# A change to a kernel

A Trainium2 kernel in raw Bass. Each change is traced through the code before it is run; then its result is given, and at the end why.

## The inputs

From the reference program:

~~~python
D_MODEL = 1024
BATCH = 1
SEQ = 512
DEPTH = 2
N_MIXERS = 2
MIX_WIDTH = D_MODEL
X_WIDTH = D_MODEL // 4
N_X_HEADS = 4
X_HEAD_DIM = X_WIDTH // N_X_HEADS
SEQ_MIX_WIDTH = MIX_WIDTH - X_WIDTH
LIN_HEAD_DIM = 128
N_LIN_HEADS = SEQ_MIX_WIDTH // LIN_HEAD_DIM
CONV_WIDTH = 4
CHUNK = 64
SB_HEAD_DIM = 64
N_SB_HEADS = SEQ_MIX_WIDTH // SB_HEAD_DIM
SB_BLOCK = 128
N_MEM = 256
D_FF = 4 * D_MODEL
EPS = 1e-6
N_A_LAYERS = (DEPTH + 1) // 2
N_B_LAYERS = DEPTH // 2
IN_A = 4 * SEQ_MIX_WIDTH + 2 * N_LIN_HEADS + X_WIDTH
IN_B = 3 * SEQ_MIX_WIDTH + X_WIDTH
DEPTH_2 = 1
HG_HEADS = 8
HG_DK = 128
HG_DV = D_MODEL // HG_HEADS
HG_KW = HG_HEADS * HG_DK
HG_VW = HG_HEADS * HG_DV
HG_CHUNK = 32
CONV_WIDTH_2 = D_MODEL
CONV_K = 31
IN_SIZES = (HG_KW, HG_KW, HG_VW, HG_VW, CONV_WIDTH_2, CONV_WIDTH_2, D_MODEL, D_MODEL)
IN_SPLITS = tuple(int(s) for s in np.cumsum(IN_SIZES)[:-1])
N_IN = sum(IN_SIZES)
PEER_HEADS = 8
PEER_NKEYS = 128
PEER_EXPERTS = PEER_NKEYS * PEER_NKEYS
def setup_inputs(seed=0):
    out = dict(first_inputs(seed))
    for name, value in second_inputs(seed + 1).items():
        if name != "x":
            out[name + "_2"] = value
    return out
def setup_inputs(seed=0):
    import zlib
    import numpy as np
    out = dict(_drawn_inputs(seed))
    spreads = {}
    factors = {'mem_norm': 3.521,
     'dt_bias_a': 8.0,
     'ada_b_2': 7.698,
     'norm1_g_2': 8.0,
     'lb_logits_2': 3.765,
     'hg_norm_g_2': 8.0,
     'conv_b_2': 64.0,
     'conv_ln_g_2': 64.0,
     'conv_ln_b_2': 64.0,
     'norm2_g_2': 40.023,
     'final_g_2': 7.812}
    for name, (base, spread) in spreads.items():
        noise = np.random.default_rng([zlib.crc32(name.encode()), seed]).standard_normal(out[name].shape)
        drawn = base * np.exp(spread * noise) if base else spread * noise
        out[name] = jnp.asarray(drawn.astype(out[name].dtype))
    for name, factor in factors.items():
        out[name] = (out[name] * factor).astype(out[name].dtype)
    return out
~~~

## The kernel

This version passes the check below. Parts that the changes do not touch are left out, as marked.

~~~python
from contextlib import ExitStack
import concourse.bass as bass
from concourse import mybir
F32 = mybir.dt.float32
F32R = mybir.dt.float32r
U32 = mybir.dt.uint32
ALU = mybir.AluOpType
ACT = mybir.ActivationFunctionType
AX_X = mybir.AxisListType.X
P = 128
SEQ = 512
D = 1024
DT = D // P
# ... lines 14 to 18 left out
XD = XW // XH
# ... lines 20 to 24 left out
CONV_A = 4
# ... lines 26 to 32 left out
PH = 8
NKEY = 128
TOPK = 16
HP = 2 * PH
RING = 4
UNIT_K = 8
UNIT_N = 256
# ... lines 40 to 48 left out
LAG = 3
# ... lines 50 to 55 left out
WIDE_FOUR = 48
OUT_SLOTS = 6
class Tile:
    def __init__(self, sem, n, bank, use):
        self.sem, self.n, self.bank, self.use = sem, n, bank, use
class Unit:
# ... lines 62 to 68 stand in the diff
        def sb(name, shape, dt=F32):
            return ctx.enter_context(nc.sbuf_tensor(name, shape, dt))
        def sem(name):
            return ctx.enter_context(nc.semaphore(name))
        ring = sb("weight_ring", [P, RING, UNIT_K * UNIT_N])
        X = sb("residual", [P, DT, SEQ])
        with nc.sbuf_tensor("split_normed", [P, DT, SEQ], F32R) as split_H:
            pass
        H = sb("normed", [P, DT, SEQ])
        with nc.sbuf_tensor("split_branch", [P, DT, SEQ], F32R) as split_Y:
            pass
        Y = sb("branch", [P, DT, SEQ])
        ARENA = 24960
        with nc.sbuf_tensor("split_arena", [P, ARENA], F32R) as split_arena:
            pass
        arena = sb("arena", [P, ARENA])
        ident = sb("ident", [P, P])
        ones = sb("ones", [P, P])
# ... lines 87 to 100 left out
        ada = sb("ada", [P, 6, DT])
        c_col = sb("silu_c", [P, DT])
        lb = sb("lower_bound", [P, 2, DT])
        eps = sb("eps", [P, 1])
# ... lines 105 to 108 left out
        rstd = sb("rstd", [P, 2, SEQ])
        small6 = sb("head_scalars", [LH, 2])
        psum = [ctx.enter_context(nc.psum_tensor(f"bank{i}", [P, 512], F32)) for i in range(8)]
        voff = {}
        at = 0
# ... lines 114 to 119 left out
        def region(off, tiles, width=SEQ):
            return arena[:, off:off + tiles * width].rearrange("p (t n) -> p t n", n=width)
        landed = [sem(f"weights_landed{i}") for i in range(RING)]
        half_done = sem("half_unit_done")
        row_done = sem("row_summed")
        psum_full = sem("psum_full")
        bank_out = [sem(f"bank_read{i}") for i in range(8)]
# ... lines 127 to 131 left out
        dve_chain = sem("dve_step")
        pool_chain = sem("pool_step")
        count = {"aux": 0, "unit": 0}
        uses = [0] * 8
        units = []
        def aux(bank):
            count["aux"] += 1
# ... lines 139 to 147 stand in the diff
        def half_tile(u, half, bank):
            uses[bank] += 1
            return Tile(half_done, 2 * u.u + half + 1, bank, uses[bank])
# ... lines 151 to 164 left out
        def close_ada():
            first = ada_tiles[-1].end if ada_tiles else 0
# ... lines 167 to 169 left out
        def column_units(w, first, n, ada=False):
# ... lines 171 to 179 left out
        norms = [aux(4)]
# ... lines 181 to 211 left out
        def split_units(us, high=False):
# ... lines 213 to 233 left out
                    m["units"], m["up_tiles"], m["down_tiles"] = uu + du, ut, dt
# ... lines 235 to 265 left out
        GH = 3
# ... lines 267 to 371 left out
        hg[HH - 1]["o"] = aux(7)
        hg[HH - 1]["sum"] = aux(5)
# ... lines 374 to 405 stand in the diff
        gain_at = 84
        x_turn_at = {max(BLK_GRP * n + 46, 86): n for n in range(TT)}
# ... lines 408 to 431 left out
        A_SMALL = (6 * LH + XT) * SEQ
# ... lines 433 to 453 left out
        def split_region(off, tiles, width=SEQ):
# ... lines 455 to 464 left out
        MIX_ORDER = list(range(MT, DT)) + list(range(MT))
# ... lines 466 to 507 left out
        def wide_w(n):
            n -= wide_units[0].split
            at = F2 + 2048 * (n % 2) if n >= WIDE_FOUR or n % 4 < 2 else A2 + 3 * DT * SEQ + 2048 * (n % 2)
            return split_arena[:, at:at + 1024], split_arena[:, at + 1024:at + 2048]
        y_split = split_Y[:, :, :].rearrange("p a n -> p (a n)")
        def out_w(n):
# ... lines 514 to 516 left out
            at = A2 + 2 * DT * SEQ + 2048 * (n % 2) if n % OUT_SLOTS < 2 else F2 + 2048 * (n % 2)
            return split_arena[:, at:at + 1024], split_arena[:, at + 1024:at + 2048]
        mod_gain = sb("modulated_gain", [P, 2, DT])
        pq_f = region(0, HP)
        key_rows = [m[:, :, :, :].rearrange("p a t n -> p (a t n)").rearrange("p (i d) -> p i d", d=P) for m in (memk, memv)]
# ... lines 522 to 524 left out
        keys_t, score_s = ring[:, 2, :], ring[:, 3, :]
        work_a, work_b = [memk[:, i, :, :].rearrange("p t n -> p (t n)") for i in range(2)]
        h_tok = Y[:, :, :].rearrange("p a n -> p (a n)").rearrange("p (t d) -> p t d", d=D)
# ... lines 528 to 532 left out
        pos_u = tk[:, 3 * HP * TOPK + NE:3 * HP * TOPK + 2 * NE].bitcast(U32).rearrange("p (h k) -> p h k", k=TOPK)
        rs = rstd[:, :, :].rearrange("p a n -> p (a n)")
# ... lines 535 to 537 left out
        experts = [rs[:, (6 + i) * NE:(7 + i) * NE].bitcast(U32) for i in range(2)]
        iota16 = sb("iota16", [P, TOPK])
        iota_i = sb("iota16_int", [P, TOPK], mybir.dt.int32)
        dots = sb("dots", [P, 4, GROUP])
        row_act = sb("row_gelu", [P, 4, GROUP])
        x_tok = memv[:, :, :, :].rearrange("p l t w -> p (l t w)")
        branch_gain, out_gain = h_flat[:, 2 * D:3 * D], h_flat[:, 3 * D:4 * D]
        square_sum, square_bias, tok_rstd = soft[:, 0, 0:2], soft[:, 1, 0:1], soft[:, 2, 0:1]
        diag = [sb("row_diagonals", [P, GROUP, P]), level_mask[:, 0:GROUP, :]]
        gate_sum = sb("gate_sum", [P, 2, PH])
        sq_ready = sem("square_ready")
        sq_used = sem("square_summed")
        sq_total = sem("squares_added")
        rstd_ready = sem("rstd_ready")
        norm_out = sem("normed_ready")
# ... lines 553 to 612 left out
        zgb_back = sem("branch_gate_landed")
        zg_back = sem("output_gate_landed")
# ... lines 615 to 620 stand in the diff
        row_landed = [sem(f"row_landed{i}") for i in range(len(row_slots))]
        diag_ready = sem("diagonals_ready")
# ... lines 623 to 627 left out
        def full(eng, t):
            eng.wait_ge(t.sem, t.n)
        def have(eng, t):
            eng.wait_ge(bank_out[t.bank], t.use)
        def free(pe, t):
            if t.use > 1:
                pe.wait_ge(bank_out[t.bank], t.use - 1)
        class Chain:
            def __init__(self, eng, s):
                self.eng, self.s, self.n = eng, s, 0
            def mark(self, ins):
                self.n += 1
                ins.then_inc(self.s, 1)
                return self.n
            def link(self, ins):
                self.eng.wait_ge(self.s, self.mark(ins))
            def wait(self, n):
                self.eng.wait_ge(self.s, n)
# ... lines 646 to 653 left out
        def blk(ap, n):
            return ap[:, n * P:(n + 1) * P]
# ... lines 656 to 664 left out
        for name, _ in VROWS:
# ... lines 666 to 675 left out
        slot_of, held, fill = [], [], []
# ... lines 677 to 694 left out
        def _(sp):
            sp.dma_start(x_rows, a["x"].rearrange("o (t p) d -> p (o t) d", p=P)).then_inc(s_x, 16)
            sp.dma_start(mem_rows, a["mem"].rearrange("o (t p) d -> p (o t) d", p=P)).then_inc(s_mem, 16)
            def load(u):
                if u.before and u.before.split is not None:
                    sp.wait_ge(split_ready, u.before.split + 2)
                elif u.before:
                    sp.wait_ge(half_done, 2 * (u.before.u + 1))
                sp.dma_start(ring[:, u.slot, 0:u.src.shape[1] * u.cols].rearrange("p (k n) -> p k n", n=u.cols),
                             u.src).then_inc(landed[u.slot], 16)
            def load_mlp(l):
                up, down = k_major(a["w_up"][l]), k_major(a["w_down"][l])
                with sp.Fori(0, QUARTERS) as i:
                    for j, u in enumerate(mlps[l]["units"]):
                        src = (up[:, :, bass.ds(i * (4 * UNIT_N) + j * UNIT_N, UNIT_N)] if j < 4 else
# ... lines 710 to 721 left out
            sp.wait_ge(half_done, 2 * (wide_units[-1].u + 1))
            for s_ in spilled:
                sp.wait_ge(s_, 16 * (3 * DT // SPILL))
            sp.dma_start(yb_f, gates_dram[0:DT].rearrange("k p n -> p k n")).then_inc(zgb_back, 16)
            sp.dma_start(H[:, :, :], gates_dram[2 * DT:3 * DT].rearrange("k p n -> p k n")).then_inc(zg_back, 16)
            for h in range(HH):
                sp.wait_ge(h_kd, h + 1)
                sp.dma_start(zga_f[:, h, :], gates_dram[DT + h]).then_inc(zga_back, 16)
                if h % 2:
                    load(ya_units[h // 2])
            sp.wait_ge(mix_ready, LH + HH)
            for i, rows in enumerate(key_rows):
                sp.dma_start(rows, a["peer_keys_2"].rearrange("o h s n d -> n (o h s) d")[:, PH * i:PH * (i + 1), :]).then_inc(
# ... lines 735 to 741 stand in the diff
                    sp.wait_ge(out_ready, 2 * n + x + 1)
                    sp.dma_start(out[0, n * P:(n + 1) * P, 512 * x:512 * (x + 1)], h_tok[:, n, 512 * x:512 * (x + 1)]).then_inc(
                        stored, 16)
            sp.wait_ge(stored, 32 * TT)
        @block.gpsimd
        def _(pool):
# ... lines 748 to 840 left out
            for i, (u, h) in enumerate((u, h) for u in ya_units + wo_units for h in range(2)):
                t = hg[HH - 1]["o"]
                place = ((h_tail, HH // 2 * (i + 1)) if i < 2 else (bank_out[t.bank], t.use) if i < 4 else
                         (half_done, 2 * (yb_units[-1].u + 1)) if i < OUT_SLOTS else
                         (half_done, 2 * ya_units[0].u + i + 1 - OUT_SLOTS))
                split_half(u, h, out_w, ((landed[u.slot], 16 * u.load), place), u.own + h + 1)
            for r in range(NROW):
                n, c = divmod(r, NE)
                for g, (h, _) in enumerate(parts[n]):
                    if c == h * TOPK:
                        pool.wait_ge(id_ready, searched[n, g])
# ... lines 852 to 858 stand in the diff
        @block.tensor
        def _(pe):
            nrm = [0]
            def norm_sum(t, width=SEQ, sq=None):
                i = nrm[0]
                nrm[0] += 1
                free(pe, t)
                for k in range(DT):
                    pe.wait_ge(sq_ready, DT * i + k + 1)
                    m = pe.matmul(psum[t.bank][:, 0:width], ones[:], sqb[:, k % 2, 0:width] if sq is None else sq[:, k, :],
                                  start=k == 0, stop=k == DT - 1)
                    if k == DT - 1:
                        m.then_inc(psum_full, 1)
                    elif sq is None:
                        m.then_inc(sq_used, 1)
            sums = [0]
            def total_sum(t, sq):
                i = nrm[0]
                nrm[0] += 1
                sums[0] += 1
                free(pe, t)
                pe.wait_ge(sq_total, sums[0])
                pe.matmul(psum[t.bank][:], ones[:], sq[:, 0, :], start=True, stop=False)
# ... lines 882 to 888 stand in the diff
                    for h in range(2):
                        product(u, h, tiles[2 * j + h], rhs, width, ready if j == 0 and h == 0 else None)
                    modulation(u.then)
            def product(u, h, t, rhs, width=SEQ, ready=None):
# ... lines 893 to 897 left out
                m.then_inc(half_done, 1)
            def modulation(u):
# ... lines 900 to 905 left out
                pe.wait_ge(mod_sum, u.ada + 1)
# ... lines 907 to 909 left out
            pre = [0]
            def normed(k):
                pe.wait_ge(norm_out, DT * pre[0] + k + 1)
            def turn(t, parts):
                free(pe, t)
                at = 0
                for src in parts:
                    r, c = src.shape
                    m = pe.transpose(psum[t.bank][0:c, at:at + r], src, ident[0:r, 0:r])
                    at += r
                m.then_inc(psum_full, 1)
# ... lines 921 to 990 left out
                split_first(m["units"], mlp_w, m["up_tiles"][0:3], each(in_hi), each(in_lo),
                            lambda k: pe.wait_ge(in_split, IN_MLP[l] + k + 1))
# ... lines 993 to 1342 left out
            for us, tiles, hi, lo, base in ((ya_units, ya_tiles, split_H, mixed_lo, IN_MIXED),
                                            (wo_units, wo_tiles, merged_hi, merged_lo, IN_MERGED)):
                hi, lo = each(hi), each(lo)
                split_first(us, out_w, tiles[0:2], hi, lo, lambda k: pe.wait_ge(in_split, base + k + 1))
                for j, t in enumerate(tiles):
                    if j >= 2:
                        u, h = us[j // 2], j % 2
# ... lines 1350 to 1371 stand in the diff
                if i % BLK_GRP == 0:
                    for t in row_sums[n]:
                        free(pe, t)
                for j in range(GROUP):
                    r = GROUP * i + j
                    for t, c in zip(row_sums[n], (0, 512)):
# ... lines 1378 to 1423 stand in the diff
                    key_scores(*score_at[i])
                if i == gain_at:
                    for x, t in enumerate(gain_turns):
                        free(pe, t)
                        for j in range(4):
                            k = 4 * (x % 2) + j
                            col = ada[:, 5, k:k + 1] if x < 2 else vcol("final_g_2", k)
                            m = pe.matmul(blk(psum[t.bank], j), col.to_broadcast([P, P]), ident[:], start=True, stop=True)
                        m.then_inc(psum_full, 1)
# ... lines 1433 to 1437 left out
        def _(act):
            ch = Chain(act, act_chain)
            for dst, src in row_parts:
                act.dma_start(dst, src).then_inc(s_vec, 16)
            act.dma_start(small6[:, 0:1], a["dt_bias_a"].rearrange("o h -> h o")).then_inc(s_small, 16)
            act.dma_start(small6[:, 1:2], a["a_log_a"].rearrange("o h -> h o")).then_inc(s_small, 16)
            nrm = [0]
            def log_exp_table():
                act.preload_act_table_set("natural_log_exp_and_others")
            def norm_scale(t, src, ready, width=SEQ, sq=None):
                for k in range(DT):
                    ready(act, k)
                    if k >= 2 and sq is None:
                        act.wait_ge(sq_used, (DT - 1) * nrm[0] + k - 1)
                    act.activation(sqb[:, k % 2, 0:width] if sq is None else sq[:, k, :], src[:, k, :],
                                   ACT.Square).then_inc(sq_ready, 1)
                if sq is None:
                    nrm[0] += 1
                norm_factor(t, width)
            def norm_factor(t, width=SEQ, scale=1.0 / D, i=0):
                full(act, t)
                act.activation(rstd[:, i, 0:width], psum[t.bank][:, 0:width], ACT.Ln, bias=eps[:, 0:1],
                               scale=scale).then_inc(bank_out[t.bank], 1)
# ... lines 1461 to 1484 left out
            def take(t, dst, func=ACT.Copy, width=SEQ, rows=slice(0, P)):
                full(act, t)
                act.activation(dst, psum[t.bank][rows, 0:width], func).then_inc(bank_out[t.bank], 1)
# ... lines 1488 to 1783 left out
            def head_rms(h):
# ... lines 1785 to 1788 left out
                act.activation(head_rstd[h % 2], psum[t.bank][:], ACT.Ln, bias=eps[:, 0:1],
                               scale=1.0 / P).then_inc(bank_out[t.bank], 1)
# ... lines 1791 to 1795 left out
            for h in range(HH):
# ... lines 1797 to 1812 left out
                act.activation(h_eb, hb_f[:, h, :], ACT.Exp).then_inc(h_tail, 1)
# ... lines 1814 to 1820 left out
            take(hg[HH - 1]["o"], hq_f[:, HH - 1, :])
            head_square(HH - 1)
            mixed_high(HH - 2)
            head_rms(HH - 1)
            mixed_high(HH - 1)
# ... lines 1826 to 1834 stand in the diff
            def gate_exp(n, g):
                es = entries(n, g)
# ... lines 1837 to 1846 stand in the diff
                full(act, t)
                act.activation(score_s[:, 2 * P * head:2 * P * (head + heads)], psum[t.bank][:, 0:2 * P * heads],
                               ACT.Copy).then_inc(bank_out[t.bank], 1)
            def token_factor(n):
                act.wait_ge(tok_sum, 2 * n + 1)
                ch.link(act.activation(x_tok[:, 0:512], h_tok[:, n, 0:512], ACT.Square, accum_out=square_sum[:, 0:1]))
                ch.mark(act.activation(square_bias, square_sum[:, 0:1], ACT.Identity, scale=1.0 / D, bias=eps[:, 0:1]))
                act.wait_ge(tok_sum, 2 * n + 2)
# ... lines 1855 to 1880 stand in the diff
                if i in exp_after:
                    gate_exp(*exp_after[i])
                if i - LAG in score_at:
                    n, g = score_at[i - LAG]
                    head, heads = parts[n][g]
                    if n:
                        act.wait_ge(id_ready, max(searched[n - 1, x] for x, (h, _) in enumerate(parts[n - 1]) if h < head + heads))
# ... lines 1888 to 1900 left out
        def _(dve):
            ch = Chain(dve, dve_chain)
            nrm = [0]
            upd = [0]
            def take(t, dst, width=SEQ, rows=slice(0, P)):
                full(dve, t)
                dve.tensor_copy(dst, psum[t.bank][rows, 0:width]).then_inc(bank_out[t.bank], 1)
            def normalize(src, dst, gain, width=SEQ, i=0):
                nrm[0] += 1
                dve.wait_ge(rstd_ready, nrm[0])
                for k in range(DT):
                    dve.scalar_tensor_tensor(dst[:, k, :], src[:, k, :], gain(k), rstd[:, i, 0:width], ALU.mult,
                                             ALU.mult).then_inc(norm_out, 1)
            def normalize_split(gain, hi, lo, base):
                nrm[0] += 1
                dve.wait_ge(rstd_ready, nrm[0])
                for k in range(DT + 1):
                    if k < DT:
                        dve.scalar_tensor_tensor(H[:, k, :], X[:, k, :], gain(k), rstd[:, 0, :], ALU.mult,
                                                 ALU.mult).then_inc(norm_out, 1)
                    if k:
                        dve.wait_ge(in_high, base + k)
# ... lines 1923 to 1934 stand in the diff
            def squares_done(n=1):
                sq_seen[0] += DT * n
            def add_branch(gain):
                nrm[0] += 1
                dve.wait_ge(rstd_ready, nrm[0])
                marks = []
                for k in range(DT + 1):
# ... lines 1942 to 1944 left out
                    if k:
                        ch.wait(marks[k - 1])
                        dve.tensor_tensor(X[:, k - 1, :], X[:, k - 1, :], Y[:, k - 1, :], ALU.add).then_inc(x_ready, 1)
            def mixed_low(l, k):
                at = MIX_ORDER.index(k)
                dve.wait_ge(in_high, IN_OUT[l] + at + 1)
                dve.tensor_tensor(low_in[k], mixed_in[k], f32(high_in[l][k]), ALU.subtract).then_inc(in_split, 1)
            def sum_modulation(u):
                if u.layer:
                    dve.wait_ge(landed[u.slot], 16 * u.load)
# ... lines 1955 to 1966 left out
            def add_branch_split(post, pre, hi, lo, base):
                nrm[0] += 1
                dve.wait_ge(rstd_ready, nrm[0])
                marks = []
# ... lines 1971 to 2399 left out
            for k, t in enumerate(ya_tiles):
# ... lines 2401 to 2405 left out
                part = sqb[:, k % 2, :]
                dve.tensor_tensor(part, psum[t.bank][:], zga_f[:, k, :], ALU.mult).then_inc(bank_out[t.bank], 1)
                have(dve, t)
                dve.tensor_tensor(part, part, yb_f[:, k, :], ALU.add).then_inc(merged, 1)
                if k:
# ... lines 2411 to 2434 stand in the diff
            def best16(groups, val, idx, src, left):
                for lo in (0, 8):
                    cur = src if lo == 0 else left
                    for i in range(groups):
                        ch.mark(dve.max(val[:, i, lo:lo + 8], cur[:, i, :]))
# ... lines 2440 to 2442 left out
                    for i in range(groups):
                        ch.wait(m - groups + 1 + i)
# ... lines 2445 to 2447 left out
                    ch.wait(ch.n)
                    if groups > 2 and lo == 0:
                        yield
            def search(n, g):
                head, nh = parts[n][g]
                halves = slice(2 * head, 2 * (head + nh))
                heads = slice(head, head + nh)
                es = slice(head * TOPK, (head + nh) * TOPK)
                ne = nh * TOPK
                sums = work_b[:, 0:nh * TOPK * TOPK]
                have(dve, peer_scores[n][g])
                yield from best16(2 * nh, top_v[:, halves, :], top_i[:, halves, :], s3[:, halves, :], left_keys)
                ch.link(dve.tensor_copy(top_f[:, halves, :], top_i[:, halves, :]))
                pair = top_v[:, halves, :].rearrange("p (h s) k -> p h s k", s=2)
                grid = [P, nh, TOPK, TOPK]
                yield
                ch.link(dve.tensor_tensor(sums.rearrange("p (h x y) -> p h x y", x=TOPK, y=TOPK),
                                          pair[:, :, 0, :].unsqueeze(3).to_broadcast(grid),
                                          pair[:, :, 1, :].unsqueeze(2).to_broadcast(grid), ALU.add))
                yield from best16(nh, best[:, heads, :], pos_u[:, heads, :], sums.rearrange("p (h c) -> p h c", c=TOPK * TOPK),
                                  left_sums)
                yield
                pos2 = pos_u[:, heads, :].rearrange("p h k -> p (h k)")
                ids = top_f[:, halves, :].rearrange("p (h s) k -> p h s k", s=2)
                hit = sums.rearrange("p (e x) -> p e x", x=TOPK)
                hit4 = sums.rearrange("p (h k x) -> p h k x", k=TOPK, x=TOPK)
                for side, dst in ((0, e_first), (1, e_second)):
                    ch.link(dve.tensor_scalar(part_u[:, es], pos2, 4 if side == 0 else 15, None,
                                              ALU.logical_shift_right if side == 0 else ALU.bitwise_and))
                    ch.link(dve.tensor_copy(part_f[:, es], part_u[:, es]))
                    ch.link(dve.tensor_tensor(hit, bc_mid(iota16[:], ne), bc_last(part_f[:, es], TOPK), ALU.is_equal))
                    ch.link(dve.tensor_tensor(hit4, hit4, ids[:, :, side, :].unsqueeze(2).to_broadcast(grid), ALU.mult))
                    ch.link(dve.tensor_reduce(dst[:, es], hit, AX_X, ALU.add))
                    yield
                ch.link(dve.scalar_tensor_tensor(e_first[:, es], e_first[:, es], float(NKEY), e_second[:, es], ALU.mult,
                                                 ALU.add))
                dve.tensor_copy(experts[n % 2][:, es], e_first[:, es]).then_inc(id_ready, 1)
                dve.tensor_tensor(gates[n % 2][:, es].rearrange("p (h k) -> p h k", k=TOPK), best[:, heads, :],
                                  best[:, heads, 0:1].to_broadcast([P, nh, TOPK]), ALU.subtract).then_inc(soft_in, 1)
            def normalize_gates(n, g):
                head, nh = parts[n][g]
                heads = slice(head, head + nh)
# ... lines 2490 to 2494 left out
            def add_rows(n):
# ... lines 2496 to 2498 left out
                for x, t in enumerate(row_sums[n]):
                    cols = slice(512 * x, 512 * (x + 1))
                    full(dve, t)
                    dve.tensor_tensor(h_tok[:, n, cols], psum[t.bank][:], branch_gain[:, cols], ALU.mult).then_inc(
                        bank_out[t.bank], 1)
                    have(dve, t)
                    dve.tensor_tensor(h_tok[:, n, cols], h_tok[:, n, cols], x_tok[:, cols], ALU.add).then_inc(tok_sum, 1)
            def finish_rows(n):
                dve.wait_ge(tok_scale, n + 1)
                for x in range(2):
                    cols = slice(512 * x, 512 * (x + 1))
                    dve.scalar_tensor_tensor(h_tok[:, n, cols], h_tok[:, n, cols], tok_rstd, out_gain[:, cols], ALU.mult,
                                             ALU.mult).then_inc(out_ready, 1)
            def diagonals(i):
                n, c = divmod(GROUP * i, NE)
                dve.wait_ge(gelu_ready, i + 1)
                if i >= 2:
                    dve.wait_ge(row_done, GROUP * (i - 1))
# ... lines 2517 to 2525 stand in the diff
            for i in range(NGRP):
                for j in range(GROUP):
                    r = GROUP * i + j
                    row = row_slots[slot_of[r]][:, 0:D]
                    if r % NE == 0:
                        for t in tok_turns[r // NE]:
                            have(dve, t)
                    dve.wait_ge(row_landed[slot_of[r]], 16 * fill[r])
# ... lines 2534 to 2570 left out
~~~

## The check

Each version is built for the chip and then run in the instruction-level simulator with its race detector on. The run must end, and the outputs must be finite and agree with the reference within bounds. A version can fail by a data race, a semaphore race, a deadlock, NaN or inf, wrong values, a read of memory that it has not written, or a refusal by the build. The simulator fills memory that was never written with NaN and refuses most reads of bytes that still belong to an earlier tile.

## Change 1, to the kernel above

~~~diff
--- before.py
+++ after.py
@@ -62,7 +62,7 @@
     def __init__(self, u, src, cols, slot, load, before):
         self.u, self.src, self.cols = u, src, cols
         self.slot, self.load, self.before = slot, load, before
-        self.then, self.split, self.own, self.high = None, None, None, None
+        self.then, self.split, self.own, self.high, self.space = None, None, None, None, None
 def build(nc, a, out):
     ctx = ExitStack()
     with ctx:
@@ -139,9 +139,10 @@
             uses[bank] += 1
             return Tile(psum_full, count["aux"], bank, uses[bank])
         slot_units = [[] for _ in range(RING)]
-        def unit(src, cols=UNIT_N, slots=RING):
-            held = slot_units[len(units) % slots]
-            u = Unit(len(units), src, cols, len(units) % slots, len(held) + 1, held[-1] if held else None)
+        def unit(src, cols=UNIT_N, slot=None):
+            slot = len(units) % RING if slot is None else slot
+            held = slot_units[slot]
+            u = Unit(len(units), src, cols, slot, len(held) + 1, held[-1] if held else None)
             held.append(u)
             units.append(u)
             return u
@@ -374,32 +375,67 @@
         ya_units, ya_tiles = column_units(a["w_a_2"][0], 0, D // UNIT_N)
         wo_units, wo_tiles = column_units(a["w_out_2"][0], 0, D // UNIT_N)
         split_units(ya_units + wo_units)
-        norms.append(aux(4))
-        FIRST = PH // 2
-        key_turn = [aux(4 + i) for i in range(HP // 4)]
         wq = k_major(a["peer_wq_2"][0])
-        def query_units():
-            return [unit(wq[:, :, UNIT_N * j:UNIT_N * (j + 1)], slots=2) for j in range(PH)]
+        key_turn = [aux(4)]
+        last_norm = [aux(2), aux(3)]
+        def query_unit(j, slot, space=None):
+            u = (unit(wq[:, :, UNIT_N * j:UNIT_N * (j + 1)], slot=slot) if space is None else
+                 Unit(len(units), wq[:, :, UNIT_N * j:UNIT_N * (j + 1)], UNIT_N, slot, 1, None))
+            if space is not None:
+                u.space = space
+                units.append(u)
+            return u
+        def same_unit(u):
+            v = Unit(len(units), None, u.cols, u.slot, u.load, None)
+            units.append(v)
+            return v
+        def reload_unit(j, slot, before):
+            u = query_unit(j, slot)
+            u.before = before
+            return u
         parts = [[(0, 1), (1, 1)] + [(h, 2) for h in range(2, PH, 2)]] + [[(h, 2) for h in range(0, PH, 2)]] * (TT - 1)
         searched = {}
         for n in range(TT):
             for g in range(len(parts[n])):
                 searched[n, g] = len(searched) + 1
-        first_units, first_tiles = query_units(), []
+        FIRST = PH // 2
+        row_space = HP * SEQ + 6 * 2 * D
+        early_space = [arena[:, row_space + i * 2 * D:row_space + (i + 1) * 2 * D] for i in range(2)]
+        first_units, first_tiles = [], []
         tok_turns = [[] for _ in range(TT)]
         peer_scores = [[] for _ in range(TT)]
-        for j, b in enumerate((0, 1, 6, 7)):
-            first_tiles.append(half_tile(first_units[j], 1, b))
-        tok_turns[0].append(aux(2))
+        for j in range(2):
+            first_units.append(query_unit(j, j))
+        for j in range(2, FIRST):
+            first_units.append(query_unit(j, j - 2, early_space[j - 2]))
+        first_tiles.append([half_tile(first_units[0], h, h) for h in range(2)])
+        key_turn.append(aux(5))
         peer_scores[0].append(aux(4))
-        tok_turns[0].append(aux(3))
-        peer_scores[0] += [aux(5), aux(4)]
+        key_turn += [aux(6), aux(7)]
+        tok_turns[0] += [aux(2), aux(3)]
+        first_tiles.append([half_tile(first_units[1], 1, 6)])
+        first_tiles.append([half_tile(first_units[2], 1, 7)])
+        peer_scores[0].append(aux(5))
+        first_tiles.append([half_tile(first_units[3], 1, 6)])
+        peer_scores[0].append(aux(4))
+        rest_units = [None] * PH
+        rest_tiles = [None] * PH
+        def rest(j, u):
+            rest_units[j] = u
+            rest_tiles[j] = [half_tile(u, h, 7 - h) for h in range(2)]
+        for j in range(2):
+            rest(j, same_unit(first_units[j]))
         for j in range(FIRST, PH):
-            first_tiles.append(half_tile(first_units[j], 1, 2 + j % 2))
-        rest_units = query_units()
-        rest_tiles = [half_tile(u, h, 6 + h) for u in rest_units for h in range(2)]
-        first_at = {1 + 2 * y: y for y in range(2 * (PH - FIRST))}
-        query_at = {17 + 2 * y: y for y in range(2 * HP)}
+            first_units.append(reload_unit(j, j % 2, rest_units[j % 2] if j < FIRST + 2 else first_units[j - 2]))
+            first_tiles.append([half_tile(first_units[j], 1, 2 + j % 2)])
+        for j in (PH - 2, PH - 1):
+            rest(j, same_unit(first_units[j]))
+        for j in range(2, PH - 2):
+            rest(j, reload_unit(j, j % 2, rest_units[j - 2 if j >= FIRST else PH - 2 + j % 2]))
+        rest_order = [PH - 2, PH - 1] + list(range(2, PH - 2))
+        first_at = {i: y for y, i in enumerate((4, 5, 7, 8, 10, 12, 13, 15))}
+        query_at = {17 + 2 * y: (rest_order[y // 4], y % 4) for y in range(4 * len(rest_order))}
+        query_at.update({y: (1, y) for y in range(4)})
         turn_at = {20 + 4 * (2 * (n - 1) + i): (n, i) for n in range(1, TT) for i in range(2)}
         score_at = {BLK_GRP * (n - 1) + 16 * g + 35: (n, g) for n in range(1, TT) for g in range(len(parts[n]))}
         score_at.update({11: (0, 3), 19: (0, 4)})
@@ -615,6 +651,9 @@
         zga_back = sem("mixer_gate_landed")
         key_ready = sem("hgrn_key_ready")
         s_keys = sem("keys_landed")
+        early_landed = [sem(f"early_query_landed{i}") for i in range(2)]
+        block_ready = sem("first_block_ready")
+        scaled_ready = sem("query_input_scaled")
         id_ready = sem("expert_ids_ready")
         soft_in = sem("gate_logits_ready")
         soft_out = sem("gate_exp_ready")
@@ -735,7 +774,12 @@
                     s_keys, 16)
             for u in wo_units:
                 load(u)
-            for u in first_units + rest_units:
+            for u in first_units[0:2]:
+                load(u)
+            sp.wait_ge(half_done, 2 * (wo_units[-1].u + 1))
+            for u, landed_early in zip(first_units[2:FIRST], early_landed):
+                sp.dma_start(u.space.rearrange("p (k n) -> p k n", n=UNIT_N), u.src).then_inc(landed_early, 16)
+            for u in first_units[FIRST:] + rest_units[2:PH - 2]:
                 load(u)
             for n in range(TT):
                 for x in range(2):
@@ -852,7 +896,9 @@
                 if held[r] is not None:
                     pool.wait_ge(row_done, held[r] + 1)
                 elif slot_of[r] >= 8:
-                    pool.wait_ge(half_done, 2 * (rest_units[-1].u + 1))
+                    pool.wait_ge(half_done, 2 * (rest_units[PH - 3].u + 1))
+                elif slot_of[r] >= 6:
+                    pool.wait_ge(half_done, 2 * (first_units[slot_of[r] - 4].u + 1))
                 pool.indirect_dma_start(row_slots[slot_of[r]], None, a["peer_uv"],
                                         bass.IndirectOffsetOnAxis(ap=experts[n % 2][:, c:c + 1], axis=0)
                                         ).then_inc(row_landed[slot_of[r]], 16)
@@ -882,7 +928,7 @@
                 pe.wait_ge(sq_ready, DT * (i + 1))
                 pe.matmul(psum[t.bank][:], ones[:], sq[:, DT - 1, :], start=False, stop=True).then_inc(psum_full, 1)
             def block_of(u, k, c, n=P):
-                return ring[:, u.slot, k * u.cols + c:k * u.cols + c + n]
+                return (ring[:, u.slot, :] if u.space is None else u.space)[:, k * u.cols + c:k * u.cols + c + n]
             def project(us, tiles, rhs, width=SEQ, ready=None):
                 for j, u in enumerate(us):
                     pe.wait_ge(landed[u.slot], 16 * u.load)
@@ -1350,22 +1396,31 @@
                         pe.wait_ge(split_ready, u.split + h + 1)
                         free(pe, t)
                         split_product(u, h, out_w, t, hi, lo)
-            total_sum(norms[4], H)
+            def keys_turn(i):
+                turn(key_turn[i], [key_rows[i // 2][:, 4 * (i % 2) + j, :] for j in range(4)])
             pe.wait_ge(s_keys, 32)
-            for i, t in enumerate(key_turn):
-                turn(t, [key_rows[i // 2][:, 4 * (i % 2) + j, :] for j in range(4)])
+            keys_turn(0)
+            sums[0] += 1
+            pe.wait_ge(sq_total, sums[0])
+            for i, (t, cols) in enumerate(zip(last_norm, (slice(0, P), slice(P, SEQ)))):
+                free(pe, t)
+                pe.matmul(psum[t.bank][:, cols], ones[:], H[:, 0, cols], start=True, stop=False)
+                pe.wait_ge(sq_ready, DT * nrm[0] + DT - 1)
+                pe.matmul(psum[t.bank][:, cols], ones[:], H[:, DT - 2, cols], start=False, stop=False)
+                pe.wait_ge(sq_ready, DT * nrm[0] + DT + i)
+                pe.matmul(psum[t.bank][:, cols], ones[:], H[:, DT - 1, cols], start=False, stop=True).then_inc(psum_full, 1)
             def key_scores(n, g):
                 t = peer_scores[n][g]
                 head, heads = parts[n][g]
                 free(pe, t)
-                for x in rest_tiles[2 * head:2 * (head + heads)] if n else first_tiles[head:head + heads]:
-                    have(pe, x)
+                for j in range(head, head + heads):
+                    for x in rest_tiles[j] if n else first_tiles[j]:
+                        have(pe, x)
+                    have(pe, key_turn[j // 2])
                 for j in range(2 * heads):
                     m = pe.matmul(blk(psum[t.bank], j), blk(pq_f[:, 2 * head + j, :], n), blk(keys_t, 2 * head + j),
                                   start=True, stop=True)
                 m.then_inc(psum_full, 1)
-            for t in key_turn:
-                have(pe, t)
             def sum_rows(i):
                 n = i // BLK_GRP
                 pe.wait_ge(diag_ready, GROUP * (i + 1))
@@ -1378,46 +1433,64 @@
                         m = pe.matmul(psum[t.bank][:], diag[i % 2][:, j, :], row_slots[slot_of[r]][:, D + c:D + c + 512],
                                       start=r % NE == 0, stop=r % NE == NE - 1)
                     m.then_inc(row_done, 1)
-            def query_piece(y):
-                x, part = divmod(y, 2)
-                u, h, t = rest_units[x // 2], x % 2, rest_tiles[x]
+            def query_piece(j, y):
+                h, part = divmod(y, 2)
+                u, t = rest_units[j], rest_tiles[j][h]
                 if part == 0:
-                    pe.wait_ge(landed[u.slot], 16 * u.load)
+                    if h == 0:
+                        pe.wait_ge(landed[u.slot], 16 * u.load)
                     free(pe, t)
                 for k in range(part * DT // 2, (part + 1) * DT // 2):
-                    if x == 0:
+                    if j == 0 and h == 0:
                         normed(k)
                     m = pe.matmul(psum[t.bank][:, P:], block_of(u, k, h * P), H[:, k, P:], start=k == 0, stop=k == DT - 1)
                 if part:
                     m.then_inc(half_done, 1)
             def first_half(j, h):
-                u, t = first_units[j], first_tiles[j]
+                u, t = first_units[j], first_tiles[j][0]
                 if h == 0:
-                    pe.wait_ge(landed[u.slot], 16 * u.load)
+                    if u.space is None:
+                        pe.wait_ge(landed[u.slot], 16 * u.load)
+                    else:
+                        pe.wait_ge(early_landed[j - 2], 16)
                     free(pe, t)
                 for k in range(DT):
-                    if j == 0 and h == 0:
-                        normed(k)
                     m = pe.matmul(blk(psum[t.bank], h), block_of(u, k, h * P), H[:, k, 0:P], start=k == 0, stop=k == DT - 1)
                 m.then_inc(half_done, 1)
+            def first_head():
+                u = first_units[0]
+                pe.wait_ge(landed[u.slot], 16 * u.load)
+                for t in first_tiles[0]:
+                    free(pe, t)
+                for k in range(DT):
+                    normed(k)
+                    for h, t in enumerate(first_tiles[0]):
+                        m = pe.matmul(blk(psum[t.bank], 0), block_of(u, k, h * P), H[:, k, 0:P], start=k == 0, stop=k == DT - 1)
+                        if k == DT - 1:
+                            m.then_inc(half_done, 1)
             def token_turn(n, x):
                 turn(tok_turns[n][x], [blk(H[:, 4 * x + j, :], n) for j in range(4)])
-            for j in range(FIRST):
+            first_head()
+            pre[0] += 1
+            keys_turn(1)
+            key_scores(0, 0)
+            for i in range(2, len(key_turn)):
+                keys_turn(i)
+            for x in range(2):
+                token_turn(0, x)
+            for j in range(1, FIRST):
                 for h in range(2):
                     first_half(j, h)
-                if j == 0:
-                    token_turn(0, 0)
-                    key_scores(0, 0)
-                    token_turn(0, 1)
-                elif j > 1:
+                if j > 1:
                     key_scores(0, j - 1)
-            pre[0] += 1
+            for y in range(4):
+                query_piece(0, y)
             for i in range(NGRP):
                 sum_rows(i)
                 if i in first_at:
                     first_half(FIRST + first_at[i] // 2, first_at[i] % 2)
                 if i in query_at:
-                    query_piece(query_at[i])
+                    query_piece(*query_at[i])
                 if i in turn_at:
                     token_turn(*turn_at[i])
                 if i in score_at:
@@ -1826,9 +1899,28 @@
             for k in range(DT):
                 act.wait_ge(merged, k + 1)
                 act.activation(merged_hi[:, k, :], sqb[:, k % 2, :], ACT.Copy).then_inc(in_high, 1)
-            norm_scale(norms[4], X, lambda eng, k: have(eng, wo_tiles[k]), sq=H)
-            for i, t in enumerate(key_turn):
-                take(t, keys_t[:, 512 * i:512 * (i + 1)])
+            first, others = slice(0, P), slice(P, SEQ)
+            for k in range(DT):
+                if k < DT - 1:
+                    have(act, wo_tiles[k])
+                    act.activation(H[:, k, :], X[:, k, :], ACT.Square).then_inc(sq_ready, 1)
+                else:
+                    act.wait_ge(block_ready, 1)
+                    act.activation(H[:, k, first], X[:, k, first], ACT.Square).then_inc(sq_ready, 1)
+            def block_factor(t, cols):
+                full(act, t)
+                act.activation(rstd[:, 0, cols], psum[t.bank][:, cols], ACT.Ln, bias=eps[:, 0:1],
+                               scale=1.0 / D).then_inc(bank_out[t.bank], 1)
+                have(act, t)
+                act.activation(rstd[:, 0, cols], rstd[:, 0, cols], ACT.Exp, scale=-0.5).then_inc(rstd_ready, 1)
+            def shift(cols, at):
+                for k in range(DT):
+                    act.wait_ge(scaled_ready, at + k + 1)
+                    act.activation(H[:, k, cols], H[:, k, cols], ACT.Identity, bias=ada[:, 3, k:k + 1]).then_inc(norm_out, 1)
+            block_factor(last_norm[0], first)
+            have(act, wo_tiles[DT - 1])
+            act.activation(H[:, DT - 1, others], X[:, DT - 1, others], ACT.Square).then_inc(sq_ready, 1)
+            shift(first, 0)
             def entries(n, g):
                 head, heads = parts[n][g]
                 return slice(head * TOPK, (head + heads) * TOPK)
@@ -1837,10 +1929,14 @@
                 act.wait_ge(soft_in, searched[n, g])
                 act.activation(gates[n % 2][:, es], gates[n % 2][:, es], ACT.Exp).then_inc(soft_out, 1)
             def take_first(j):
-                t = first_tiles[j]
+                t = first_tiles[j][0]
                 full(act, t)
                 act.activation(pq_f[:, 2 * j:2 * j + 2, 0:P], chunks(psum[t.bank])[:, 0:2, :], ACT.Copy).then_inc(
                     bank_out[t.bank], 1)
+            def take_rest(j, h):
+                t = rest_tiles[j][h]
+                full(act, t)
+                act.activation(pq_f[:, 2 * j + h, P:], psum[t.bank][:, P:], ACT.Copy).then_inc(bank_out[t.bank], 1)
             def take_scores(n, g):
                 head, heads = parts[n][g]
                 t = peer_scores[n][g]
@@ -1855,26 +1951,31 @@
                 ch.link(act.activation(x_tok[:, 512:1024], h_tok[:, n, 512:1024], ACT.Square, accum_out=square_sum[:, 1:2]))
                 ch.link(act.activation(tok_rstd, square_sum[:, 1:2], ACT.Ln, scale=1.0 / D, bias=square_bias))
                 act.activation(tok_rstd, tok_rstd, ACT.Exp, scale=-0.5).then_inc(tok_scale, 1)
-            for j in range(FIRST):
-                take_first(j)
-                if j == 0:
-                    take(tok_turns[0][0], h_tok[:, 0, 0:512])
-                    take_scores(0, 0)
-                    take(tok_turns[0][1], h_tok[:, 0, 512:1024])
-                elif j > 1:
-                    take_scores(0, j - 1)
+            for h, t in enumerate(first_tiles[0]):
+                take(t, pq_f[:, h, 0:P], width=P)
+            take_scores(0, 0)
+            block_factor(last_norm[1], others)
+            for i in range(1, len(key_turn)):
+                take(key_turn[i], keys_t[:, 512 * i:512 * (i + 1)])
+            for x in range(2):
+                take(tok_turns[0][x], h_tok[:, 0, 512 * x:512 * (x + 1)])
+            take_first(1)
+            take_first(2)
+            take_scores(0, 1)
+            take_first(3)
+            take_scores(0, 2)
+            shift(others, DT)
             gate_exp(0, 0)
+            for h in range(2):
+                take_rest(0, h)
             gate_exp(0, 1)
             for i in range(NGRP):
                 act.wait_ge(dot_ready, GROUP * (i + 1))
                 act.activation(row_act[:, i % 4, :], dots[:, i % 4, :], ACT.Gelu).then_inc(gelu_ready, 1)
                 if i - LAG in first_at and first_at[i - LAG] % 2:
                     take_first(FIRST + first_at[i - LAG] // 2)
-                if i - LAG in query_at and query_at[i - LAG] % 2:
-                    x = query_at[i - LAG] // 2
-                    t = rest_tiles[x]
-                    full(act, t)
-                    act.activation(pq_f[:, x, P:], psum[t.bank][:, P:], ACT.Copy).then_inc(bank_out[t.bank], 1)
+                if i - LAG in query_at and query_at[i - LAG][1] % 2:
+                    take_rest(query_at[i - LAG][0], query_at[i - LAG][1] // 2)
                 if i - LAG in turn_at:
                     n, x = turn_at[i - LAG]
                     take(tok_turns[n][x], h_tok[:, n, 512 * x:512 * (x + 1)])
@@ -1923,12 +2024,12 @@
                         dve.tensor_tensor(lo[:, k - 1, :], H[:, k - 1, :], f32(hi[:, k - 1, :]), ALU.subtract).then_inc(
                             in_split, 1)
             sq_seen = [0]
-            def add_square(sq, k):
+            def add_square(sq, k, last=DT - 2):
                 if k == 0:
                     return
                 dve.wait_ge(sq_ready, sq_seen[0] + k + 1)
                 m = dve.tensor_tensor(sq[:, 0, :], sq[:, 0, :], sq[:, k, :], ALU.add)
-                if k < DT - 2:
+                if k < last:
                     ch.link(m)
                 else:
                     m.then_inc(sq_total, 1)
@@ -2411,24 +2512,23 @@
                     merged_rest(k - 1)
             merged_rest(DT - 1)
             squares_done(2)
+            first, others = slice(0, P), slice(P, SEQ)
             for k, t in enumerate(wo_tiles):
                 full(dve, t)
-                dve.scalar_tensor_tensor(X[:, k, :], psum[t.bank][:], ada[:, 2, k:k + 1], X[:, k, :], ALU.mult,
-                                         ALU.add).then_inc(bank_out[t.bank], 1)
-                if k:
-                    add_square(H, k - 1)
-            nrm[0] += 1
-            dve.wait_ge(rstd_ready, nrm[0])
-            for cols in (slice(0, P), slice(P, SEQ)):
-                marks = []
-                for k in range(DT + 1):
-                    if k < DT:
-                        marks.append(ch.mark(dve.scalar_tensor_tensor(H[:, k, cols], X[:, k, cols], mod_gain[:, 1, k:k + 1],
-                                                                      rstd[:, 0, cols], ALU.mult, ALU.mult)))
-                    if k:
-                        ch.wait(marks[k - 1])
-                        dve.tensor_scalar(H[:, k - 1, cols], H[:, k - 1, cols], ada[:, 3, k - 1:k], None,
-                                          ALU.add).then_inc(norm_out, 1)
+                for cols in (slice(0, SEQ),) if k < DT - 1 else (first, others):
+                    m = dve.scalar_tensor_tensor(X[:, k, cols], psum[t.bank][:, cols], ada[:, 2, k:k + 1], X[:, k, cols], ALU.mult,
+                                                 ALU.add)
+                    m.then_inc(block_ready if cols == first else bank_out[t.bank], 1)
+                if 1 <= k < DT - 1:
+                    add_square(H, k - 1, DT - 3)
+            take(key_turn[0], keys_t[:, 0:512])
+            def scale_input(cols):
+                nrm[0] += 1
+                dve.wait_ge(rstd_ready, nrm[0])
+                for k in range(DT):
+                    dve.scalar_tensor_tensor(H[:, k, cols], X[:, k, cols], mod_gain[:, 1, k:k + 1], rstd[:, 0, cols], ALU.mult,
+                                             ALU.mult).then_inc(scaled_ready, 1)
+            scale_input(first)
             s3 = score_s.rearrange("p (i c) -> p i c", c=P)
             left_keys = work_a.rearrange("p (i c) -> p i c", c=P)
             left_sums = work_a.rearrange("p (h c) -> p h c", c=TOPK * TOPK)
@@ -2517,9 +2617,11 @@
                 for j in range(GROUP):
                     dve.tensor_scalar(diag[i % 2][:, j, :], ident[:], row_act[:, i % 4, j:j + 1],
                                       gates[n % 2][:, c + j:c + j + 1], ALU.mult, ALU.mult).then_inc(diag_ready, 1)
-            for g in range(2):
-                for _ in search(0, g):
-                    pass
+            for _ in search(0, 0):
+                pass
+            scale_input(others)
+            for _ in search(0, 1):
+                pass
             for g in range(2):
                 normalize_gates(0, g)
             walk = iter(())
~~~

### Trace

1. The hunks in order.
   - `Unit` gains `space`, and `unit` takes an explicit `slot`.
   - The plan creates `key_turn` on banks 4, 5, 6, 7 and `last_norm` on banks 2, 3. Query units go to ring slots 0 and 1, two early units sit in the arena, and `same_unit` reuses loads. `rest_order`, `first_at` and `query_at` change.
   - New semaphores are `early_landed`, `block_ready` and `scaled_ready`.
   - SP loads two query units, then the two early ones, then the reloads.
   - Pool gets new waits for row slots 6, 7 and >= 8.
   - PE: `block_of` reads `u.space`; `total_sum(norms[4], H)` becomes two column blocks; key turns are spread out; `first_head` and `query_piece(j, y)` are new.
   - ACT: squares, `block_factor`, `shift`, `take_rest` and a new order of takes.
   - DVE: `add_square` gets `last`, the X update of k=7 is split, key turn 0 is taken here, and `scale_input(first)`, `search(0, 0)`, `scale_input(others)`, `search(0, 1)` replace the single normalisation.

2. Does `half_done` still count in unit order? Creation order is first 0..3, rest 0, 1, first 4..7, rest 6, 7, rest 2..5. PE runs `first_head`, first 1..3, `query_piece(0, y)` and rest 1 at i=0..3. First 4..7 follow at i=4,5,7,8,10,12,13,15, then `rest_order` 6,7,2,3,4,5 at 17..63. Each unit adds two, so `2 * u.u + half + 1` matches.

3. Do the reloads overwrite live weights? First 4 has `before` = rest 0 (slot 0) and first 5 has rest 1. First 6 and 7 wait on first 4 and 5. Rest 2 and 3 wait on rest 6 and 7, and rest 4 and 5 wait on rest 2 and 3. `load` waits `half_done >= 2 * (before.u + 1)`. `same_unit` copies `u.load` and stays out of `slot_units`, so the `landed` values stay right.

4. The early space starts at 16*512 + 6*2048 = 20480 and ends at 24576, below 24960. SP waits for `half_done` of the last `wo_units` before writing, so every output product is past. PE waits `early_landed[j - 2]` at 16. Pool holds slots 6 and 7 by `half_done` of first units 2 and 3. That reuse is closed. Slots >= 8 wait for `rest_units[PH - 3]`, unit 5, the last in order.

5. The `psum_full` order of the printed `aux` calls is key turn 0, norms (2, 3), key turn 1 (5), scores (4), key turns 2, 3, token turns (2, 3), scores (5), scores (4). PE issues exactly that. Bank 6 passes from key turn 2 to first tile 1, then first tile 3, then rest 0 h=1. Each has its `free`, and ACT takes them in the same order.

6. Is the sum of squares whole? `add_square(H, k - 1, DT - 3)` runs for k-1 = 0..5, and k=5 raises `sq_total`. H[:, 0] then holds squares 0..5, and PE adds 6 and 7. ACT raises `sq_ready` 7 times, then once for the first block and once for the others. PE waits offsets 7, 8 and 9. The sum is complete, and the two blocks use separate banks, so ACT reading bank 2 does not meet PE writing bank 3.

7. `block_ready` comes from the k=7 first-column update only, because `cols == first` is false for `slice(0, SEQ)`. ACT squares the other columns after `have(act, wo_tiles[DT - 1])`. `norm_out` rises by 8 and then 8, and `pre[0]` moves between. `shift` waits `scaled_ready` at k+1 and at DT+k+1, so DVE's write of H is complete before ACT's in-place add.

8. Does `search(0, 0)` overwrite key rows? `work_a` and `work_b` lie in `memk`, read by key turns 0 and 1. PE runs `keys_turn(1)` before `key_scores(0, 0)`, and DVE waits `have` on those scores. The read is past.

9. Deadlock in the loop: `key_scores(0, 3)` at i=11 needs first tile 5, finished at i=8 and taken by ACT at its i=11, right after that `gelu_ready`. Tile 7, from i=15, is taken at 18, before i=19. No cycle appears.

10. What else lives in `rstd`? `rs = rstd[:, :, :].rearrange("p a n -> p (a n)")` is 1024 words, and `experts = [rs[:, (6 + i) * NE:(7 + i) * NE]...]`. With NE = PH*TOPK = 128 these are words 768..1023. Experts are therefore clear of `rstd[:, 0, :]`, words 0..511.

11. Step 10 covers only experts, which are sections 6 and 7 of eight. The definitions of `part_u`, `part_f`, `e_first`, `e_second` and `gates` are left out. There are exactly six such NE-wide arrays (gates count two), and the experts start at section 6 of the same `rs`, directly after three left-out lines. The printed numbering leaves just sections 0..5 for them. This is an inference from the printed offsets, not a line seen.

12. Under that layout four of the six lie in words 0..511, three of them in 128..511. `search(0, 0)` has head 0, nh 1, `es` = 0:16. It writes `part_u[:, es]`, `part_f[:, es]`, `e_first[:, es]`, `e_second[:, es]` and `gates[0][:, es]`. Only `gates[1]` escapes for n=0, so at least two written pieces fall in words 128..511, such as 128..143 or 256..271.

13. Who uses those words then? ACT, after `take_scores(0, 0)`, runs `block_factor(last_norm[1], others)`, an Ln and an Exp writing `rstd[:, 0, 128:512]`. DVE leaves `have(dve, peer_scores[0][0])` on the same `take_scores`, and its search has no wait on `rstd_ready`. The wait for the second block's factors comes only in `scale_input(others)`, after the search. Nothing orders ACT's writes with DVE's. If ACT lands first, the search spoils factors that `scale_input(others)` then reads.

14. Before the change both column blocks were normalised ahead of every search, behind one `rstd_ready` wait, so reusing `rstd` was safe. The diff moves a search between the blocks and touches no line of the `rs` layout. `normalize_gates(0, g)` still comes later and adds nothing new.

15. Weighing: counts, banks, ring slots and early space close. The remaining fault is the overlap of search scratch with `rstd[:, 0, others]`, unordered between ACT and DVE. The race detector would be expected to meet it before any value comparison. The doubt is the left-out layout. The forecast is a data race.

Verdict before the run: it fails with a data race (chance of passing: 27 in 100).

### Result

The version failed with a data race.

~~~text
RaceCondition: Single-core race (core 0)
WRITE(rstd) without proper synchronization with prior op WRITE(rstd) which is Activation instruction #1077, but this WRITE is only synchronized with Activation instructions through #1075.
Prior Instruction I-16163 : ACT Activation wait:S[bank_read3]>=102 out=[dt.float32@rstd_set+128:[[1024, 128], [1, 384]]] in=[dt.float32@rstd_set+128:[[1024, 128], [1, 384]], 0, -0.5, 0] func=ActivationFunctionType.Exp  update:S[rstd_ready]++1
Current Instruction I-20196 : DVE TensorCopy wait:S[dve_step]>=430 out=[dt.float32@rstd_set+128:[[1024, 128], [1, 16]]] in=[dt.uint32@rstd_set:[[1024, 128], [1, 16]]]  update:S[dve_step]++1
~~~

## Trying a fix

Step 13 found it: I-16163 is the Exp of `block_factor(last_norm[1], others)`, 384 words at `rstd_set+128`; I-20196, a 16-word DVE copy there, likely fills `part_f` in `search(0, 0)`. The factors need other storage until `scale_input(others)`; idle `pq_f[:, 0, others]` keeps the early search.

~~~diff
--- before.py
+++ after.py
@@ -1908,15 +1908,15 @@
                     act.wait_ge(block_ready, 1)
                     act.activation(H[:, k, first], X[:, k, first], ACT.Square).then_inc(sq_ready, 1)
-            def block_factor(t, cols):
+            def block_factor(t, cols, factor):
                 full(act, t)
-                act.activation(rstd[:, 0, cols], psum[t.bank][:, cols], ACT.Ln, bias=eps[:, 0:1],
+                act.activation(factor, psum[t.bank][:, cols], ACT.Ln, bias=eps[:, 0:1],
                                scale=1.0 / D).then_inc(bank_out[t.bank], 1)
                 have(act, t)
-                act.activation(rstd[:, 0, cols], rstd[:, 0, cols], ACT.Exp, scale=-0.5).then_inc(rstd_ready, 1)
+                act.activation(factor, factor, ACT.Exp, scale=-0.5).then_inc(rstd_ready, 1)
             def shift(cols, at):
                 for k in range(DT):
                     act.wait_ge(scaled_ready, at + k + 1)
                     act.activation(H[:, k, cols], H[:, k, cols], ACT.Identity, bias=ada[:, 3, k:k + 1]).then_inc(norm_out, 1)
-            block_factor(last_norm[0], first)
+            block_factor(last_norm[0], first, rstd[:, 0, first])
             have(act, wo_tiles[DT - 1])
             act.activation(H[:, DT - 1, others], X[:, DT - 1, others], ACT.Square).then_inc(sq_ready, 1)
@@ -1955,5 +1955,5 @@
                 take(t, pq_f[:, h, 0:P], width=P)
             take_scores(0, 0)
-            block_factor(last_norm[1], others)
+            block_factor(last_norm[1], others, pq_f[:, 0, others])
             for i in range(1, len(key_turn)):
                 take(key_turn[i], keys_t[:, 512 * i:512 * (i + 1)])
@@ -2523,11 +2523,11 @@
                     add_square(H, k - 1, DT - 3)
             take(key_turn[0], keys_t[:, 0:512])
-            def scale_input(cols):
+            def scale_input(cols, factor):
                 nrm[0] += 1
                 dve.wait_ge(rstd_ready, nrm[0])
                 for k in range(DT):
-                    dve.scalar_tensor_tensor(H[:, k, cols], X[:, k, cols], mod_gain[:, 1, k:k + 1], rstd[:, 0, cols], ALU.mult,
+                    dve.scalar_tensor_tensor(H[:, k, cols], X[:, k, cols], mod_gain[:, 1, k:k + 1], factor, ALU.mult,
                                              ALU.mult).then_inc(scaled_ready, 1)
-            scale_input(first)
+            scale_input(first, rstd[:, 0, first])
             s3 = score_s.rearrange("p (i c) -> p i c", c=P)
             left_keys = work_a.rearrange("p (i c) -> p i c", c=P)
@@ -2620,5 +2620,5 @@
             for _ in search(0, 0):
                 pass
-            scale_input(others)
+            scale_input(others, pq_f[:, 0, others])
             for _ in search(0, 1):
                 pass
~~~

ACT no longer writes `rstd` beside the search. `take_rest(0, 0)` overwrites the new place only after `shift(others, DT)` has counted all sixteen `scaled_ready` steps, so every DVE read is past. `key_scores(0, 0)` reads only columns 0:128. No count or space total changes. The risk is an earlier tenant of those arena words in left-out lines, or a second race hidden by the first; both weigh moderately. Chance of passing: 80 in 100.

The patched version passed the check.

The run confirms that moving the second block's factors out of `rstd` closes the race and that no further fault shows in the simulator; the patched version was not run on a chip. The patch cures the fault: the search before `scale_input(others)` stays, with no added wait. That the arena words of `pq_f[:, 0, others]` had no earlier user still at work rested on left-out lines, and only the run bears it out.

## Why change 1 failed

Two engines may write overlapping bytes only with a wait between them. The message applies that rule, and the Trainium skill's overview, "The Big Picture", calls unsynchronised access to one memory a real hazard. Before the change, one `rstd_ready` wait and both column loops stood ahead of every search.

On a chip, the search could replace normalisation factors before `scale_input(others)` reads them, if ACT lands first (not run).

The trace in hindsight. The decision came in steps 12 and 13: 16-wide scratch inside words 128 to 511, and no `rstd_ready` wait for the second block's factors before the search. The message confirms the example "128..143" and puts the copy's uint32 input at word 0, which agrees with the section layout of step 11. Steps 11 and 12 rested on left-out definitions, inferred from experts being sections 6 and 7 and from six NE-wide arrays; the result settles two of those places, not the other four. Step 4's row-slot placement also rests on left-out lines. The patched version passed with every count of steps 2 to 9 untouched, which supports those closings.

To carry over. When a change splits a normalisation into column blocks and moves other work between them, list every alias of the factor buffer. Check that waits order each access of the moved work to those bytes against the other engine's writes and reads of the second block's factors, and that neither side overwrites a value that the other still needs.
